# A change to a kernel

A Trainium2 kernel in Tile for eight cores. Each change is traced through the code before it is run; then its result is given, and at the end why.

## The inputs

From the reference program:

~~~python
D_MODEL = 2048
BATCH = 1
SEQ = 256
DEPTH = 1
CHUNK = 64
D_PLE = 256
FOX_HEAD_DIM = 64
FOX_WIDTH = D_MODEL // 2
FOX_HEADS = FOX_WIDTH // FOX_HEAD_DIM
Q_BLOCK = 128
SSD_HEAD_DIM = 64
SSD_WIDTH = D_MODEL // 2
SSD_HEADS = SSD_WIDTH // SSD_HEAD_DIM
SSD_GROUPS = 2
SSD_STATE = 128
SSD_CONV = 4
SSD_CONV_DIM = SSD_WIDTH + 2 * SSD_GROUPS * SSD_STATE
MIX_WIDTH = FOX_WIDTH + SSD_WIDTH
IN_SPLITS = [
    FOX_WIDTH,
    FOX_WIDTH,
    FOX_WIDTH,
    FOX_HEADS,
    SSD_WIDTH,
    SSD_GROUPS * SSD_STATE,
    SSD_GROUPS * SSD_STATE,
    SSD_WIDTH,
    SSD_HEADS,
]
IN_COLS = int(sum(IN_SPLITS))
D_FF = 5632
FFN_CONV = 3
EPS = 1e-6
kernel_name = "hybrid_fox_ssd_convffn_ple"
_drawn_inputs = setup_float32
def setup_float32(seed: int = 0) -> dict:
    key = jax.random.key(0)
    ks = jax.random.split(key, 24)
    f32 = jnp.float32
    def nrm(k, shape, scale):
        return jax.random.normal(k, shape, f32) * scale
    def gain(k, shape):
        return 1.0 + 0.05 * jax.random.normal(k, shape, f32)
    dt0 = jnp.exp(jax.random.uniform(ks[8], (DEPTH, SSD_HEADS), f32,
                                     np.log(1e-3).astype(np.float32), np.log(1e-1).astype(np.float32)))
    dt_bias = dt0 + jnp.log(-jnp.expm1(-dt0))
    return {
        "x": jax.random.normal(ks[0], (BATCH, SEQ, D_MODEL), f32),
        "p": jax.random.normal(ks[1], (DEPTH, BATCH, SEQ, D_PLE), f32),
        "mix_norm_w": gain(ks[2], (DEPTH, D_MODEL)),
        "w_in": nrm(ks[3], (DEPTH, D_MODEL, IN_COLS), D_MODEL ** -0.5),
        "fox_forget_bias": jax.random.uniform(ks[4], (DEPTH, FOX_HEADS), f32, 1.0, 4.0),
        "ssd_conv_w": nrm(ks[5], (DEPTH, SSD_CONV, SSD_CONV_DIM), SSD_CONV ** -0.5),
        "ssd_conv_b": nrm(ks[6], (DEPTH, SSD_CONV_DIM), 0.02),
        "ssd_dt_bias": dt_bias,
        "ssd_A_log": jnp.log(jax.random.uniform(ks[7], (DEPTH, SSD_HEADS), f32, 1.0, 16.0)),
        "ssd_D": gain(ks[9], (DEPTH, SSD_HEADS)),
        "ssd_norm_w": gain(ks[10], (DEPTH, SSD_WIDTH)),
        "w_out": nrm(ks[11], (DEPTH, MIX_WIDTH, D_MODEL), MIX_WIDTH ** -0.5),
        "ffn_norm_w": gain(ks[12], (DEPTH, D_MODEL)),
        "w_gate_up": nrm(ks[13], (DEPTH, D_MODEL, 2 * D_FF), D_MODEL ** -0.5),
        "ffn_conv_w": nrm(ks[14], (DEPTH, FFN_CONV, D_FF), FFN_CONV ** -0.5),
        "ffn_conv_b": nrm(ks[15], (DEPTH, D_FF), 0.02),
        "w_down": nrm(ks[16], (DEPTH, D_FF, D_MODEL), D_FF ** -0.5),
        "ple_norm_w": gain(ks[17], (DEPTH, D_MODEL)),
        "w_ple_gate": nrm(ks[18], (DEPTH, D_MODEL, D_MODEL), D_MODEL ** -0.5),
        "w_ple_proj": nrm(ks[19], (DEPTH, D_PLE, D_MODEL), D_PLE ** -0.5),
        "final_norm_w": gain(ks[20], (D_MODEL,)),
    }
def setup_float32(seed=0):
    import zlib
    import numpy as np
    out = dict(_drawn_inputs(seed))
    spreads = {}
    factors = {'ssd_conv_b': 3.428, 'ffn_conv_b': 6.964, 'ple_norm_w': 8.0}
    for name, (base, spread) in spreads.items():
        noise = np.random.default_rng([zlib.crc32(name.encode()), seed]).standard_normal(out[name].shape)
        drawn = base * np.exp(spread * noise) if base else spread * noise
        out[name] = __import__('jax').numpy.asarray(drawn.astype(out[name].dtype))
    for name, factor in factors.items():
        out[name] = (out[name] * factor).astype(out[name].dtype)
    return out
def setup_inputs():
    return {k: jnp.asarray(v).astype(jnp.bfloat16) for k, v in setup_float32(0).items()}
~~~

## The kernel

This version passes the check below.

~~~python
from contextlib import ExitStack
from concourse import mybir
import concourse.bass as bass
ALU = mybir.AluOpType
AF = mybir.ActivationFunctionType
AX = mybir.AxisListType
AXES = ("core_a", "core_b", "hbm")
EPS = 1e-6
NEG = -1e30
DEPTH = 5
CS = (0, 128, 384)
def input_shard_spec():
    return {
        "fox_forget_bias": (None, AXES),
        "ssd_dt_bias": (None, AXES),
        "ssd_A_log": (None, AXES),
        "ssd_D": (None, AXES),
        "ssd_norm_w": (None, AXES),
        "w_out": (None, None, AXES),
        "ffn_norm_w": (None, AXES),
        "ffn_conv_w": (None, None, AXES),
        "ffn_conv_b": (None, AXES),
        "w_down": (None, None, AXES),
        "ple_norm_w": (None, AXES),
        "w_ple_gate": (None, None, AXES),
        "w_ple_proj": (None, None, AXES),
        "final_norm_w": (AXES,),
    }
class VF:
    def __init__(self, f):
        self.f = f
        self.b = f[:].bitcast(mybir.dt.bfloat16)
    def __getitem__(self, i):
        return self.b[i]
def kernel(tc, ins, outs):
    nc = tc.nc
    bf = mybir.dt.bfloat16
    f32 = mybir.dt.float32
    out = outs[0]
    V, S, G, T = nc.vector, nc.scalar, nc.gpsimd, nc.tensor
    pid = nc.partition_id()
    grp = pid // 4
    groups = [list(range(8))]
    with tc.sbuf_pool(name="w", bufs=1) as W, tc.sbuf_pool(name="wk", bufs=2) as K2, \
            tc.sbuf_pool(name="wk1", bufs=1) as K1, \
            tc.psum_pool(name="mm", bufs=5) as PM, tc.psum_pool(name="mx", bufs=3) as PX, ExitStack() as es:
        E = es.enter_context(tc.sbuf_pool(name="early", bufs=1))
        win = ins["w_in"][0].rearrange("(k p) c -> p k c", p=128)
        xv = ins["x"][0].rearrange("(t p) d -> p t d", p=128)
        xt = E.tile([128, 2, 2048], bf, name="xt")
        nc.sync.dma_start(out=xt[:, 0, :], in_=xv[:, 0, :])
        pr = W.tile([16, 128], bf, name="pr")
        S.dma_start(out=pr[:], in_=ins["mix_norm_w"][0].rearrange("(a b) -> a b", b=128))
        wfd = E.tile([128, 16, 4], bf, name="wfd")
        def const(name, dt, base, fill, pattern, cm, op):
            c = W.tile([128, 128], dt, name=name)
            G.memset(c[:], base)
            G.affine_select(out=c[:], in_=c[:], pattern=pattern, compare_op=op, fill=fill, base=0,
                            channel_multiplier=cm)
            return c
        idb = const("idb", bf, 0.0, 1.0, [[-1, 128]], 1, ALU.not_equal)
        mhalf = W.tile([128, 1], f32, name="mhalf")
        G.memset(mhalf[:], -0.5)
        idf = const("idf", f32, 0.0, 1.0, [[-1, 128]], 1, ALU.not_equal)
        cbz = W.tile([128, 512], bf, name="cbz")
        V.memset(cbz[:], 0.0)
        on_h = W.tile([128, 128], bf, name="on_h")
        V.memset(on_h[:], 0.5)
        hp = W.tile([128, 4, 2], bf, name="hp")
        cvr = E.tile([4, 512], bf, name="cvr")
        pr2 = W.tile([5, 128], bf, name="pr2")
        fcr = E.tile([4, 768], bf, name="fcr")
        cw = ins["ssd_conv_w"][0]
        cb = ins["ssd_conv_b"]
        offs = {
            "xs": pid * 128 + 3088, "B": grp * 128 + 4112, "C": grp * 128 + 4368,
            "z": pid * 128 + 4624, "k": pid * 128 + 1024, "q": pid * 128, "v": pid * 128 + 2048,
        }
        wi = {}
        for n in ("xs", "B", "C", "z", "k", "q", "v"):
            wi[n] = E.tile([128, 16, 128], bf, name="wi_" + n)
            nc.sync.dma_start(out=wi[n][:], in_=win[:, :, bass.ds(offs[n], 128)])
            if n == "xs":
                nc.sync.dma_start(out=wfd[:, :, 0:2], in_=win[:, :, bass.ds(pid * 2 + 3072, 2)])
                nc.sync.dma_start(out=wfd[:, :, 2:4], in_=win[:, :, bass.ds(pid * 2 + 5648, 2)])
                for i, p in enumerate(("fox_forget_bias", "ssd_dt_bias")):
                    nc.sync.dma_start(out=hp[:, i, :], in_=ins[p][0].partition_broadcast(128))
            elif n == "B":
                for i, p in enumerate(("ssd_A_log", "ssd_D")):
                    nc.sync.dma_start(out=hp[:, 2 + i, :], in_=ins[p][0].partition_broadcast(128))
                for a, m, o in ((0, 128, pid * 128), (128, 384, grp * 128 + 1024)):
                    nc.sync.dma_start(out=cvr[:, a:a + m], in_=cw[:, bass.ds(o, m)])
            elif n == "C":
                for a, m, o in ((0, 128, pid * 128), (128, 384, grp * 128 + 1024)):
                    nc.sync.dma_start(out=cbz[0:1, a:a + m], in_=cb[:, bass.ds(o, m)])
                nc.sync.dma_start(out=pr2[4:5, :], in_=ins["ssd_norm_w"][0:1, :])
            elif n == "z":
                nc.sync.dma_start(out=pr2[0:2, :], in_=ins["ffn_norm_w"][0].rearrange("(a b) -> a b", b=128))
                nc.sync.dma_start(out=pr2[2:4, :], in_=ins["ple_norm_w"][0].rearrange("(a b) -> a b", b=128))
            elif n == "k":
                nc.sync.dma_start(out=fcr[0:3, 0:704], in_=ins["ffn_conv_w"][0])
                nc.sync.dma_start(out=fcr[3:4, 0:704], in_=ins["ffn_conv_b"][0:1, :])
        nc.sync.dma_start(out=xt[:, 1, :], in_=xv[:, 1, :])
        xo = W.tile([128, 2, 256], bf, name="xo")
        nc.sync.dma_start(out=xo[:], in_=xv[:, :, bass.ds(pid * 256, 256)])
        chain = []
        def wload(out, in_):
            d = nc.sync.dma_start(out=out, in_=in_)
            if len(chain) >= DEPTH:
                tc.add_manual_dep(d.ins, chain[-DEPTH].ins.name,
                                  mybir.DependencyInfo(mybir.DependencyClass.Sync, mybir.DependencyReason.DATA), reason="prefetch depth")
            chain.append(d)
        wo = W.tile([128, 16, 256], bf, name="wo")
        wov = ins["w_out"][0].rearrange("(k p) c -> p k c", p=128)
        for h in range(8):
            wload(wo[:, 2 * h:2 * h + 2, :], wov[:, 2 * h:2 * h + 2, :])
        wgu = W.tile([128, 16, 2, 704], bf, name="wgu")
        wguv = ins["w_gate_up"][0].rearrange("(k p) c -> p k c", p=128)
        for g in range(2):
            for c in range(16):
                wload(wgu[:, c, g, :], wguv[:, c, bass.ds(pid * 704 + g * 5632, 704)])
        wd = W.tile([128, 8, 6, 256], bf, name="wd")
        V.memset(wd[64:128, :, 5, :], 0.0)
        wdv = ins["w_down"][0].rearrange("(r q) c -> r q c", q=704)
        for r in range(8):
            for a, b in ((0, 3), (3, 5)):
                wload(wd[:, r, a:b, :], wdv[r, a * 128:b * 128, :].rearrange("(k p) c -> p k c", p=128))
        wload(wd[0:64, :, 5, :], wdv[:, 640:704, :].rearrange("r p c -> p r c"))
        pt = W.tile([128, 2, 256], bf, name="pt")
        wload(pt[:], ins["p"][0, 0].rearrange("(t p) d -> p t d", p=128))
        wpp = W.tile([128, 2, 256], bf, name="wpp")
        wload(wpp[:], ins["w_ple_proj"][0].rearrange("(k p) c -> p k c", p=128))
        fnb = W.tile([128, 256], bf, name="fnb")
        wload(fnb[:], ins["final_norm_w"][:].partition_broadcast(128))
        tri = const("tri", f32, 1.0, 0.0, [[1, 128]], -1, ALU.is_ge)
        mkl = const("mkl", bf, 0.0, NEG, [[1, 128]], -1, ALU.is_ge)
        mkq = const("mkq", bf, 0.0, NEG, [[-1, 128]], 1, ALU.is_ge)
        sgt = const("sgt", f32, 1.0, 0.0, [[-1, 128]], 1, ALU.is_gt)
        onf = W.tile([128, 128], f32, name="onf")
        V.memset(onf[:], 1.0)
        oc2 = W.tile([128, 1], bf, name="oc2")
        V.memset(oc2[:], 1.0 / 2048)
        oc1 = W.tile([128, 1], bf, name="oc1")
        V.memset(oc1[:], 1.0 / 1024)
        uc = W.tile([128, 3, 259], bf, name="uc")
        V.memset(uc[:, :, 0:3], 0.0)
        gs = W.tile([128, 6, 258], bf, name="gs")
        V.memset(gs[:], 0.0)
        prT = W.tile([128, 32], f32, name="prT")
        ps = PX.tile([128, 32], bf, name="px")
        T.transpose(ps[:, 0:16], pr[:], idb[0:16, 0:16])
        V.tensor_copy(prT[:, 0:16], ps[:, 0:16])
        mixw, ffw, plw, sdw = prT[:, 0:16], prT[:, 16:18], prT[:, 18:20], prT[:, 20:21]
        ssq = W.tile([128, 2], f32, name="ssq")
        rsc = W.tile([128, 2], f32, name="rsc")
        hT = E.tile([128, 16, 256], bf, name="hT")
        rsb = W.tile([128, 2, 128], f32, name="rsb")
        junk = E.tile([128, 2048], bf, name="junk")
        def xprep(t):
            tsl = slice(t * 128, t * 128 + 128)
            for g in range(4):
                ps = PM.tile([128, 4, 128], bf, name="pm")
                for k in range(4):
                    kk = 4 * g + k
                    T.transpose(ps[:, k, :], xt[:, t, kk * 128:(kk + 1) * 128], idb[:])
                V.tensor_tensor(out=hT[:, 4 * g:4 * g + 4, tsl], in0=ps[:],
                                in1=mixw[:, 4 * g:4 * g + 4].unsqueeze(2).to_broadcast([128, 4, 128]), op=ALU.mult)
            S.activation(junk[:], xt[:, t, :], AF.Square, accum_out=ssq[:, t:t + 1])
            V.tensor_scalar(ssq[:, t:t + 1], ssq[:, t:t + 1], 1.0 / 2048, EPS, ALU.mult, ALU.add)
            G.tensor_tensor(out=rsc[:, t:t + 1], in0=ssq[:, t:t + 1], in1=mhalf[:], op=ALU.pow)
            ps = PX.tile([128, 128], f32, name="px")
            T.matmul(ps[:], rsc[:, t:t + 1].to_broadcast([128, 128]), idf[:], start=True, stop=True)
            S.copy(rsb[:, t, :], ps[:])
        def rs(t, n):
            return rsb[:, t, :].unsqueeze(1).to_broadcast([128, n, 128])
        z4 = W.tile([128, 2, 4], f32, name="z4")
        sp = W.tile([128, 2, 4], f32, name="sp")
        e4 = W.tile([128, 2, 4], f32, name="e4")
        dA = W.tile([128, 2, 2], f32, name="dA")
        Ah = W.tile([128, 2], f32, name="Ah")
        hb = hp[:, 0:2, :].rearrange("p a b -> p (a b)")
        def gates(t):
            ps = PX.tile([128, 4], f32, name="px")
            for k in range(16):
                T.matmul(ps[:], hT[:, k, t * 128:t * 128 + 128], wfd[:, k, :], start=(k == 0), stop=(k == 15))
            V.scalar_tensor_tensor(z4[:, t, :], ps[:], rsc[:, t:t + 1], hb, ALU.mult, ALU.add)
            V.tensor_scalar(z4[:, t, 0:2], z4[:, t, 0:2], -1.0, None, ALU.mult)
            V.scalar_tensor_tensor(e4[:, t, :], z4[:, t, :], -1.0, z4[:, t, :], ALU.mult, ALU.max)
            S.activation(e4[:, t, :], e4[:, t, :], AF.Exp, scale=-1.0)
            if t == 0:
                S.activation(Ah[:], hp[:, 2, :], AF.Exp)
            S.activation(e4[:, t, :], e4[:, t, :], AF.Ln, bias=1.0)
            V.scalar_tensor_tensor(sp[:, t, :], z4[:, t, :], 0.0, e4[:, t, :], ALU.max, ALU.add)
            V.scalar_tensor_tensor(dA[:, t, :], sp[:, t, 2:4], -1.0, Ah[:], ALU.mult, ALU.mult)
        xprep(0)
        gates(0)
        ps = PX.tile([128, 32], bf, name="px")
        T.transpose(ps[:, 0:5], pr2[:], idb[0:5, 0:5])
        V.tensor_copy(prT[:, 16:21], ps[:, 0:5])
        cvc = W.tile([128, 3, 4], f32, name="cvc")
        ps = PX.tile([128, 3, 4], bf, name="px")
        for i in range(3):
            T.transpose(ps[:, i, :], cvr[:, CS[i]:CS[i] + 128], idb[0:4, 0:4])
        V.tensor_copy(cvc[:], ps[:])
        cdg = W.tile([128, 3, 4, 128], bf, name="cdg")
        for i in range(3):
            for k in range(4):
                V.tensor_scalar(cdg[:, i, k, :], idb[:], cvc[:, i, k:k + 1], 0.5, ALU.mult, ALU.mult)
        dcl = W.tile([128, 1], f32, name="dcl")
        V.tensor_copy(dcl[0:64, :], hp[0:64, 3, 0:1])
        V.tensor_copy(dcl[64:128, :], hp[64:128, 3, 1:2])
        ddg = W.tile([128, 128], bf, name="ddg")
        V.tensor_scalar(ddg[:], idb[:], dcl[:], None, ALU.mult)
        qT = W.tile([128, 2, 256], bf, name="qT")
        V.memset(qT[:], 0.0)
        kT = W.tile([128, 256], bf, name="kT")
        vn = W.tile([128, 2, 192], bf, name="vn")
        V.memset(vn[:, :, 64:128], 0.0)
        zh = W.tile([128, 256], f32, name="zh")
        def ends(ap):
            return ap.rearrange("p (a b) -> p a b", a=3)[:, 0:3:2, :]
        def in_proj(t):
            tsl = slice(t * 128, t * 128 + 128)
            ps = PM.tile([128, 4, 128], f32, name="pm")
            for i, n in enumerate(("xs", "B", "C")):
                for k in range(16):
                    T.matmul(ps[:, i, :], wi[n][:, k, :], hT[:, k, tsl], start=(k == 0), stop=(k == 15))
            V.tensor_tensor(out=uc[:, :, 3 + t * 128:131 + t * 128], in0=ps[:, 0:3, :], in1=rs(t, 3), op=ALU.mult)
            pz = {}
            for n in ("z", "k", "q", "v"):
                ps = pz[n] = PM.tile([128, 128], f32, name="pm")
                for k in range(16):
                    a, b = wi[n][:, k, :], hT[:, k, tsl]
                    if n == "v":
                        a, b = b, a
                    T.matmul(ps[:], a, b, start=(k == 0), stop=(k == 15))
                if n == "z":
                    V.scalar_tensor_tensor(zh[:, tsl], ps[:], 0.5, rsb[:, t, :], ALU.mult, ALU.mult)
                elif n == "k":
                    V.tensor_tensor(out=kT[:, tsl], in0=ps[:], in1=rsb[:, t, :], op=ALU.mult)
                elif n == "q":
                    for h in range(2):
                        hs = slice(64 * h, 64 * h + 64)
                        V.scalar_tensor_tensor(qT[hs, h, tsl], ps[hs, :], 0.125, rsb[hs, t, :], ALU.mult, ALU.mult)
                else:
                    V.tensor_scalar(ends(vn[:, t, :]), ps[:].rearrange("p (a b) -> p a b", a=2), rsc[:, t:t + 1], None,
                                    ALU.mult)
        xbc = W.tile([128, 3, 256], bf, name="xbc")
        xn = W.tile([128, 2, 192], bf, name="xn")
        V.memset(xn[:, :, 64:128], 0.0)
        pay = [VF(W.tile([128, 129], f32, name="pay%d" % t)) for t in range(2)]
        yev = [VF(W.tile([128, 8, 129], f32, name="yev%d" % t)) for t in range(2)]
        def bcol(ap):
            return ap.to_broadcast([128, 128])
        def fox(t):
            nk = t + 1
            sc = PX.tile([128, 2, 256], f32, name="px")
            for h in range(2):
                hs = slice(64 * h, 64 * h + 64)
                T.matmul(sc[:, h, 0:128 * nk], qT[:, h, t * 128:t * 128 + 128], kT[:, 0:128 * nk], start=True, stop=False)
                T.matmul(sc[:, h, 0:128], bcol(sp[:, 0, h:h + 1]), tri[:], start=False, stop=False)
                if t == 1:
                    T.matmul(sc[:, h, 128:256], bcol(sp[:, 0, h:h + 1]), onf[:], start=False, stop=False)
                    T.matmul(sc[:, h, 128:256], bcol(sp[:, 1, h:h + 1]), tri[:], start=False, stop=False)
                T.matmul(sc[:, h, t * 128:t * 128 + 128], idb[:], mkq[:], start=False, stop=True)
            nm = K2.tile([128, 2], f32, name="nm")
            V.tensor_reduce(nm[:], sc[:, :, 0:128 * nk], AX.X, ALU.max, negate=True)
            pe = K2.tile([128, 2, 256], bf, name="pe")
            sm = K2.tile([128, 2], f32, name="sm")
            for h in range(2):
                S.activation(pe[:, h, 0:128 * nk], sc[:, h, 0:128 * nk], AF.Exp, bias=nm[:, h:h + 1],
                             accum_out=sm[:, h:h + 1])
            V.reciprocal(sm[:], sm[:])
            for h in range(2):
                V.tensor_scalar(pe[:, h, 0:128 * nk], pe[:, h, 0:128 * nk], sm[:, h:h + 1], None, ALU.mult)
            pT = PX.tile([128, 2, 2, 128], bf, name="px")
            for h in range(2):
                for b in range(nk):
                    T.transpose(pT[:, h, b, :], pe[:, h, b * 128:(b + 1) * 128], idb[:])
            pTs = K1.tile([128, 2, 2, 128], bf, name="pTs")
            V.tensor_copy(pTs[:, :, 0:nk, :], pT[:, :, 0:nk, :])
            yp = PX.tile([128, 128], f32, name="px")
            for h in range(2):
                for b in range(nk):
                    T.matmul(yp[:], vn[:, b, 64 * h:64 * h + 128], pTs[:, h, b, :], start=(h == 0 and b == 0),
                             stop=(h == 1 and b == nk - 1))
            S.copy(pay[t][:, 0:128], yp[:])
        def ssd(t):
            tsl = slice(t * 128, t * 128 + 128)
            cv = PX.tile([128, 3, 128], f32, name="px")
            for i in range(3):
                for k in range(4):
                    T.matmul(cv[:, i, :], cdg[:, i, k, :], uc[:, i, t * 128 + k:t * 128 + k + 128], start=(k == 0), stop=False)
                T.matmul(cv[:, i, :], cbz[:, CS[i]:CS[i] + 128], on_h[:], start=False, stop=True)
            th = K2.tile([128, 3, 128], f32, name="th")
            S.activation(th[:], cv[:], AF.Tanh)
            V.scalar_tensor_tensor(xbc[:, :, tsl], th[:], 1.0, cv[:], ALU.add, ALU.mult)
            xp = PX.tile([128, 128], bf, name="px")
            T.transpose(xp[:], xbc[:, 0, tsl], idb[:])
            V.tensor_copy(ends(xn[:, t, :]), xp[:].rearrange("p (a b) -> p a b", a=2))
            ab = PX.tile([128, 4, 128], f32, name="px")
            for h in range(2):
                T.matmul(ab[:, h, :], bcol(dA[:, t, h:h + 1]), tri[:], start=True, stop=False)
                T.matmul(ab[:, h, :], idb[:], mkl[:], start=False, stop=True)
                if t == 1:
                    T.matmul(ab[:, 2 + h, :], bcol(dA[:, t, h:h + 1]), tri[:], start=True, stop=True)
            cl = PX.tile([128, 2, 2], f32, name="px")
            T.matmul(cl[:, 0, :], tri[:], dA[:, t, :], start=True, stop=True)
            if t == 1:
                T.matmul(cl[:, 1, :], sgt[:], dA[:, 0, :], start=True, stop=True)
            na = K2.tile([128, 2, 2], f32, name="na")
            V.tensor_scalar(na[:, 0, :], cl[:, 0, :], -1.0, None, ALU.mult)
            if t == 1:
                V.tensor_copy(na[:, 1, :], cl[:, 1, :])
            de = K1.tile([128, 4, 128], f32, name="de")
            for h in range(2):
                S.activation(de[:, h, :], ab[:, h, :], AF.Exp, bias=na[:, 0, h:h + 1])
                if t == 1:
                    S.activation(de[:, 2 + h, :], ab[:, 2 + h, :], AF.Exp, bias=na[:, 1, h:h + 1])
            gp = PX.tile([128, 2, 128], f32, name="px")
            T.matmul(gp[:, 0, :], xbc[:, 1, tsl], xbc[:, 2, tsl], start=True, stop=True)
            if t == 1:
                T.matmul(gp[:, 1, :], xbc[:, 1, 0:128], xbc[:, 2, tsl], start=True, stop=True)
            wm = K1.tile([128, 4, 128], bf, name="wm")
            for h in range(2):
                V.scalar_tensor_tensor(wm[:, h, :], de[:, h, :], sp[:, t, 2 + h:3 + h], gp[:, 0, :], ALU.mult, ALU.mult)
                if t == 1:
                    V.scalar_tensor_tensor(wm[:, 2 + h, :], de[:, 2 + h, :], sp[:, 0, 2 + h:3 + h], gp[:, 1, :],
                                           ALU.mult, ALU.mult)
            yp = PX.tile([128, 128], f32, name="px")
            T.matmul(yp[:], ddg[:], xbc[:, 0, tsl], start=True, stop=False)
            for h in range(2):
                hs = slice(64 * h, 64 * h + 128)
                if t == 1:
                    T.matmul(yp[:], xn[:, 0, hs], wm[:, 2 + h, :], start=False, stop=False)
                T.matmul(yp[:], xn[:, t, hs], wm[:, h, :], start=False, stop=(h == 1))
            tz = K2.tile([128, 128], f32, name="tz")
            S.activation(tz[:], zh[:, tsl], AF.Tanh)
            V.scalar_tensor_tensor(tz[:], tz[:], 1.0, zh[:, tsl], ALU.add, ALU.mult)
            yg = K2.tile([128, 128], f32, name="yg")
            V.tensor_tensor(out=yg[:], in0=yp[:], in1=tz[:], op=ALU.mult)
            V.tensor_scalar(pay[t][:, 128:256], yg[:], sdw, None, ALU.mult)
            sq = K2.tile([128, 128], bf, name="sqy")
            S.activation(sq[:], yg[:], AF.Square)
            ss = PX.tile([128, 1], f32, name="px")
            T.matmul(ss[:], sq[:], oc1[:], start=True, stop=True)
            V.tensor_scalar(pay[t].f[:, 128:129], ss[:], EPS / 8, None, ALU.add)
        def gather(dst, src, t):
            with tc.collective(replica_groups=groups, shared_outs=[dst.f[:]], sems=1, stream="s%d" % t) as cc:
                (recv,) = cc.sems
                inc = cc.remote_dma_broadcast_einops(dst.f[:], src.f[:], remote_sem=recv, repeat="R p f -> S p R f")
                cc.wait_inc(recv, inc, acquire=[dst.f[:]])
        def rstd_col(ev):
            st = K2.tile([128, 1], f32, name="st")
            V.tensor_reduce(st[:], ev.f[:, :, 128:129].rearrange("p r o -> p (r o)"), AX.X, ALU.add)
            G.tensor_tensor(out=st[:], in0=st[:], in1=mhalf[:], op=ALU.pow)
            return st
        def rstd_bc(st, name):
            ps = PX.tile([128, 128], f32, name="px")
            T.matmul(ps[:], bcol(st[:]), idf[:], start=True, stop=True)
            r = K2.tile([128, 128], f32, name=name)
            S.copy(r[:], ps[:])
            return r
        xoT = W.tile([128, 2, 256], bf, name="xoT")
        x1 = W.tile([128, 2, 256], f32, name="x1")
        hp1 = [VF(W.tile([128, 129], f32, name="hp1%d" % t)) for t in range(2)]
        def xres():
            ps = PX.tile([128, 2, 256], bf, name="px")
            for j in range(2):
                for t in range(2):
                    T.transpose(ps[:, j, t * 128:t * 128 + 128], xo[:, t, j * 128:j * 128 + 128], idb[:])
            V.tensor_copy(xoT[:], ps[:])
        def payload(dst, x, w):
            V.tensor_tensor(out=dst[:, 0:256].rearrange("p (j f) -> p j f", j=2), in0=x,
                            in1=w.unsqueeze(2).to_broadcast([128, 2, 128]), op=ALU.mult)
            sq = K2.tile([128, 2, 128], bf, name="sqx")
            S.activation(sq[:], x, AF.Square)
            ss = PX.tile([128, 1], f32, name="px")
            for j in range(2):
                T.matmul(ss[:], sq[:, j, :], oc2[:], start=(j == 0), stop=(j == 1))
            V.tensor_scalar(dst.f[:, 128:129], ss[:], EPS / 8, None, ALU.add)
        def out_proj(t):
            tsl = slice(t * 128, t * 128 + 128)
            st = rstd_col(yev[t])
            ps = PM.tile([128, 4, 128], f32, name="pm")
            for j in range(2):
                js = slice(128 * j, 128 * j + 128)
                for k in range(8):
                    T.matmul(ps[:, j, :], wo[:, k, js], yev[t][:, k, 0:128], start=(k == 0), stop=False)
                T.matmul(ps[:, j, :], idb[:], xoT[:, j, tsl], start=False, stop=True)
                for k in range(8):
                    T.matmul(ps[:, 2 + j, :], wo[:, 8 + k, js], yev[t][:, k, 128:256], start=(k == 0), stop=(k == 7))
            r = rstd_bc(st, "rs1")
            tm = K1.tile([128, 2, 128], f32, name="tm")
            V.tensor_tensor(out=tm[:], in0=ps[:, 2:4, :], in1=r[:].unsqueeze(1).to_broadcast([128, 2, 128]), op=ALU.mult)
            V.tensor_tensor(out=x1[:, :, tsl], in0=ps[:, 0:2, :], in1=tm[:], op=ALU.add)
            payload(hp1[t], x1[:, :, tsl], ffw)
        fcc = W.tile([128, 6, 4], f32, name="fcc")
        wtl = W.tile([128, 16, 128], bf, name="wtl")
        def ffn_params():
            ps = PX.tile([128, 6, 4], bf, name="px")
            for i in range(6):
                n = 128 if i < 5 else 64
                T.transpose(ps[0:n, i, :], fcr[:, i * 128:i * 128 + n], idb[0:4, 0:4])
            V.tensor_scalar(fcc[:, 0:5, :], ps[:, 0:5, :], 0.5, None, ALU.mult)
            V.tensor_scalar(fcc[0:64, 5, :], ps[0:64, 5, :], 0.5, None, ALU.mult)
        def tail_weights():
            for g in range(2):
                V.tensor_copy(wtl[:, :, 64 * g:64 * g + 64], wgu[:, :, g, 640:704])
        def gate_up(t, g):
            if g == 0:
                st = rstd_col(hev[t])
                self_r[t] = st
            def h(k):
                return hev[t][:, k // 2, (k % 2) * 128:(k % 2) * 128 + 128]
            gsl = slice(2 + t * 128, 130 + t * 128)
            tl = (3 * g, 3 * g + 1, 3 * g + 2)
            nu = 3 - g
            ps = PM.tile([128, 4, 128], f32, name="pm")
            for i, m in enumerate(tl):
                for k in range(16):
                    w = wgu[:, k, 0, m * 128:m * 128 + 128] if m < 5 else wtl[:, k, :]
                    T.matmul(ps[:, i, :], w, h(k), start=(k == 0), stop=(k == 15))
            if g == 0:
                self_r[t] = rstd_bc(self_r[t], "rs2")
            r = self_r[t]
            def rb(n):
                return r[:].unsqueeze(1).to_broadcast([128, n, 128])
            up = K2.tile([128, 3, 128], bf, name="up")
            V.tensor_tensor(out=gs[:, tl[0]:tl[0] + nu, gsl], in0=ps[:, 0:nu, :], in1=rb(nu), op=ALU.mult)
            if g == 1:
                V.tensor_tensor(out=gs[0:64, 5, gsl], in0=ps[0:64, 2, :], in1=r[0:64, :], op=ALU.mult)
                V.tensor_tensor(out=up[0:64, 2, :], in0=ps[64:128, 2, :], in1=r[64:128, :], op=ALU.mult)
            pu = PM.tile([128, 4, 128], f32, name="pm")
            for i in range(nu):
                m = tl[i]
                for k in range(16):
                    T.matmul(pu[:, i, :], wgu[:, k, 1, m * 128:m * 128 + 128], h(k), start=(k == 0), stop=(k == 15))
            cv = K2.tile([128, 3, 128], f32, name="cvf")
            for i, m in enumerate(tl):
                n = 128 if m < 5 else 64
                o = t * 128
                S.activation(cv[0:n, i, :], gs[0:n, m, o + 2:o + 130], AF.Identity, bias=fcc[0:n, m, 3:4],
                             scale=fcc[0:n, m, 2:3])
                for k in (1, 0):
                    V.scalar_tensor_tensor(cv[0:n, i, :], gs[0:n, m, o + k:o + k + 128], fcc[0:n, m, k:k + 1],
                                           cv[0:n, i, :], ALU.mult, ALU.add)
            th = K2.tile([128, 3, 128], f32, name="thf")
            sl = K2.tile([128, 3, 128], bf, name="s1")
            for p, a, b in ([(128, 0, 3)] if g == 0 else [(128, 0, 2), (64, 2, 3)]):
                S.activation(th[0:p, a:b, :], cv[0:p, a:b, :], AF.Tanh)
                V.scalar_tensor_tensor(sl[0:p, a:b, :], th[0:p, a:b, :], 1.0, cv[0:p, a:b, :], ALU.add, ALU.mult)
            V.tensor_tensor(out=up[:, 0:nu, :], in0=pu[:, 0:nu, :], in1=rb(nu), op=ALU.mult)
            for p, a, b in ([(128, 0, 3)] if g == 0 else [(128, 0, 2), (64, 2, 3)]):
                V.tensor_tensor(out=act[t][0:p, g, a:b, :], in0=up[0:p, a:b, :], in1=sl[0:p, a:b, :], op=ALU.mult)
        self_r = {}
        def gather_act(t, g):
            with tc.collective(replica_groups=groups, shared_outs=[aev[t][g][:]], sems=1, stream="a%d" % g) as cc:
                (recv,) = cc.sems
                inc = cc.remote_dma_broadcast_einops(aev[t][g][:], act[t][:, g, :, :].rearrange("p i f -> p (i f)"),
                                                     remote_sem=recv, repeat="R p f -> S p R f")
                cc.wait_inc(recv, inc, acquire=[aev[t][g][:]])
        hp2 = [VF(W.tile([128, 129], f32, name="hp2%d" % t)) for t in range(2)]
        x2n = [W.tile([128, 256], f32, name="x2n%d" % t) for t in range(2)]
        def down(t):
            tsl = slice(t * 128, t * 128 + 128)
            ps = PM.tile([128, 2, 128], f32, name="pm")
            for j in range(2):
                for g in range(2):
                    for r in range(8):
                        for i in range(3):
                            T.matmul(ps[:, j, :], wd[:, r, 3 * g + i, 128 * j:128 * j + 128],
                                     aev[t][g][:, r, i * 128:i * 128 + 128],
                                     start=(g == 0 and r == 0 and i == 0), stop=(g == 1 and r == 7 and i == 2))
            x2 = K1.tile([128, 2, 128], f32, name="x2")
            V.tensor_tensor(out=x2[:], in0=ps[:], in1=x1[:, :, tsl], op=ALU.add)
            payload(hp2[t], x2[:], plw)
            ps = PX.tile([128, 256], f32, name="px")
            for j in range(2):
                T.transpose(ps[:, j * 128:j * 128 + 128], x2[:, j, :], idf[:])
            S.copy(x2n[t][:], ps[:])
        pjh = W.tile([128, 2, 256], f32, name="pjh")
        def ple_proj():
            pT = W.tile([128, 2, 256], bf, name="pT2")
            ps = PX.tile([128, 2, 256], bf, name="px")
            for j in range(2):
                for t in range(2):
                    T.transpose(ps[:, j, t * 128:t * 128 + 128], pt[:, t, j * 128:j * 128 + 128], idb[:])
            V.tensor_copy(pT[:], ps[:])
            for t in range(2):
                ps = PX.tile([128, 256], f32, name="px")
                for j in range(2):
                    T.matmul(ps[:], pT[:, j, t * 128:t * 128 + 128], wpp[:, j, :], start=(j == 0), stop=(j == 1))
                V.tensor_scalar(pjh[:, t, :], ps[:], 0.5, None, ALU.mult)
        pay4 = [VF(W.tile([128, 129], f32, name="pay4%d" % t)) for t in range(2)]
        def ple(t):
            st = rstd_col(pev[t])
            V.tensor_scalar(st[:], st[:], 0.5, None, ALU.mult)
            ps = PM.tile([128, 256], f32, name="pm")
            for k in range(16):
                T.matmul(ps[:], pev[t][:, k // 2, (k % 2) * 128:(k % 2) * 128 + 128], wpg[:, k, :],
                         start=(k == 0), stop=(k == 15))
            th = K1.tile([128, 256], f32, name="thp")
            S.activation(th[:], ps[:], AF.Tanh, scale=st[:])
            V.scalar_tensor_tensor(th[:], th[:], 1.0, pjh[:, t, :], ALU.add, ALU.mult)
            x3 = K1.tile([128, 256], f32, name="x3")
            V.tensor_tensor(out=x3[:], in0=th[:], in1=x2n[t][:], op=ALU.add)
            V.tensor_tensor(out=pay4[t][:, 0:256], in0=x3[:], in1=fnb[:], op=ALU.mult)
            ss = K2.tile([128, 1], f32, name="ss4")
            sq = K2.tile([128, 256], bf, name="sq4")
            S.activation(sq[:], x3[:], AF.Square, accum_out=ss[:])
            V.tensor_scalar(pay4[t].f[:, 128:129], ss[:], 1.0 / 2048, EPS / 8, ALU.mult, ALU.add)
        def final(t):
            st = rstd_col(oev[t])
            V.tensor_scalar(oev[t][:, 0:4, 0:256], oev[t][:, 0:4, 0:256], st[:], None, ALU.mult)
            V.tensor_scalar(oev[t][:, 4:8, 0:256], oev[t][:, 4:8, 0:256], st[:], None, ALU.mult)
            ov = out[0].rearrange("(t p) (r d) -> p t r d", p=128, r=8)
            nc.sync.dma_start(out=ov[:, t, :, :], in_=oev[t][:, :, 0:256])
        in_proj(0)
        ffn_params()
        ssd(0)
        fox(0)
        xres()
        gather(yev[0], pay[0], 0)
        out_proj(0)
        hev = [VF(W.tile([128, 8, 129], f32, name="hev0"))]
        gather(hev[0], hp1[0], 0)
        xprep(1)
        gates(1)
        in_proj(1)
        ssd(1)
        fox(1)
        gather(yev[1], pay[1], 1)
        es.close()
        L = es.enter_context(tc.sbuf_pool(name="late", bufs=1, reuse_waits="tile"))
        hev.append(VF(L.tile([128, 8, 129], f32, name="hev1")))
        act = [L.tile([128, 2, 3, 128], bf, name="act%d" % t) for t in range(2)]
        for t in range(2):
            G.memset(act[t][64:128, 1, 2, :], 0.0)
        aev = [[L.tile([128, 8, 384], bf, name="aev%d%d" % (t, g)) for g in range(2)] for t in range(2)]
        pev = yev
        oev = [VF(L.tile([128, 8, 129], f32, name="oev%d" % t)) for t in range(2)]
        wpg = L.tile([128, 16, 256], bf, name="wpg")
        wpgv = ins["w_ple_gate"][0].rearrange("(k p) c -> p k c", p=128)
        for h in range(8):
            wload(wpg[:, 2 * h:2 * h + 2, :], wpgv[:, 2 * h:2 * h + 2, :])
        gate_up(0, 0)
        tail_weights()
        out_proj(1)
        gather(hev[1], hp1[1], 1)
        gather_act(0, 0)
        gate_up(0, 1)
        gather_act(0, 1)
        ple_proj()
        gate_up(1, 0)
        gather_act(1, 0)
        gate_up(1, 1)
        gather_act(1, 1)
        down(0)
        gather(pev[0], hp2[0], 0)
        down(1)
        gather(pev[1], hp2[1], 1)
        ple(0)
        gather(oev[0], pay4[0], 0)
        ple(1)
        gather(oev[1], pay4[1], 1)
        final(0)
        final(1)
~~~

## The check

Each version is built for the chip and then run in the instruction-level simulator with its race detector on. The run must end, and the outputs must be finite and agree with the reference within bounds. A version can fail by a data race, a semaphore race, a deadlock, NaN or inf, wrong values, a read of memory that it has not written, or a refusal by the build. The simulator fills memory that was never written with NaN and refuses most reads of bytes that still belong to an earlier tile. Tile gives a tile its slot at its first write; tiles of one tag take their slots in the order in which the code first writes them, while other ready work may be reordered; a deadlock over slots is found when the kernel is built. The race detector takes semaphore waits and drains, with what follows from them, as order. Queue order serves between TensorE's matmuls and transposes, except in the row-tile case below; on another engine it does not order a compute instruction's write after an earlier compute instruction's read, whatever the distance. It also counts as data races, when nothing orders them, two engines on one PSUM bank and 32-partition quadrant, reads included; two matmuls from different row tiles of one tiling mode into one bank and quadrant; and two Pool instructions in which different Q7 cores both read or both write the same 16 partitions, the cores being counted from each operand's start partition. A wait on an engine's compute instruction covers its earlier compute instructions. Most reads of SBUF or PSUM bytes last written under another tensor's name are refused, padding included.

## Change 1, to the kernel above

~~~diff
--- before.py
+++ after.py
@@ -44,7 +44,8 @@
     with tc.sbuf_pool(name="w", bufs=1) as W, tc.sbuf_pool(name="wk", bufs=2) as K2, \
             tc.sbuf_pool(name="wk1", bufs=1) as K1, \
             tc.psum_pool(name="mm", bufs=5) as PM, tc.psum_pool(name="mx", bufs=3) as PX, ExitStack() as es:
-        E = es.enter_context(tc.sbuf_pool(name="early", bufs=1))
+        ee = ExitStack()
+        E = ee.enter_context(tc.sbuf_pool(name="early", bufs=1))
         win = ins["w_in"][0].rearrange("(k p) c -> p k c", p=128)
         xv = ins["x"][0].rearrange("(t p) d -> p t d", p=128)
         xt = E.tile([128, 2, 2048], bf, name="xt")
@@ -85,6 +86,7 @@
                 nc.sync.dma_start(out=wfd[:, :, 2:4], in_=win[:, :, bass.ds(pid * 2 + 5648, 2)])
                 for i, p in enumerate(("fox_forget_bias", "ssd_dt_bias")):
                     nc.sync.dma_start(out=hp[:, i, :], in_=ins[p][0].partition_broadcast(128))
+                nc.sync.dma_start(out=xt[:, 1, :], in_=xv[:, 1, :])
             elif n == "B":
                 for i, p in enumerate(("ssd_A_log", "ssd_D")):
                     nc.sync.dma_start(out=hp[:, 2 + i, :], in_=ins[p][0].partition_broadcast(128))
@@ -100,7 +102,6 @@
             elif n == "k":
                 nc.sync.dma_start(out=fcr[0:3, 0:704], in_=ins["ffn_conv_w"][0])
                 nc.sync.dma_start(out=fcr[3:4, 0:704], in_=ins["ffn_conv_b"][0:1, :])
-        nc.sync.dma_start(out=xt[:, 1, :], in_=xv[:, 1, :])
         xo = W.tile([128, 2, 256], bf, name="xo")
         nc.sync.dma_start(out=xo[:], in_=xv[:, :, bass.ds(pid * 256, 256)])
         chain = []
@@ -146,6 +147,7 @@
         V.memset(uc[:, :, 0:3], 0.0)
         gs = W.tile([128, 6, 258], bf, name="gs")
         V.memset(gs[:], 0.0)
+        es.enter_context(tc.manual_schedule(engines={mybir.EngineType.PE, mybir.EngineType.DVE, mybir.EngineType.Activation}))
         prT = W.tile([128, 32], f32, name="prT")
         ps = PX.tile([128, 32], bf, name="px")
         T.transpose(ps[:, 0:16], pr[:], idb[0:16, 0:16])
@@ -168,6 +170,7 @@
             S.activation(junk[:], xt[:, t, :], AF.Square, accum_out=ssq[:, t:t + 1])
             V.tensor_scalar(ssq[:, t:t + 1], ssq[:, t:t + 1], 1.0 / 2048, EPS, ALU.mult, ALU.add)
             G.tensor_tensor(out=rsc[:, t:t + 1], in0=ssq[:, t:t + 1], in1=mhalf[:], op=ALU.pow)
+        def xstat(t):
             ps = PX.tile([128, 128], f32, name="px")
             T.matmul(ps[:], rsc[:, t:t + 1].to_broadcast([128, 128]), idf[:], start=True, stop=True)
             S.copy(rsb[:, t, :], ps[:])
@@ -179,38 +182,39 @@
         dA = W.tile([128, 2, 2], f32, name="dA")
         Ah = W.tile([128, 2], f32, name="Ah")
         hb = hp[:, 0:2, :].rearrange("p a b -> p (a b)")
-        def gates(t):
-            ps = PX.tile([128, 4], f32, name="px")
-            for k in range(16):
-                T.matmul(ps[:], hT[:, k, t * 128:t * 128 + 128], wfd[:, k, :], start=(k == 0), stop=(k == 15))
-            V.scalar_tensor_tensor(z4[:, t, :], ps[:], rsc[:, t:t + 1], hb, ALU.mult, ALU.add)
-            V.tensor_scalar(z4[:, t, 0:2], z4[:, t, 0:2], -1.0, None, ALU.mult)
-            V.scalar_tensor_tensor(e4[:, t, :], z4[:, t, :], -1.0, z4[:, t, :], ALU.mult, ALU.max)
-            S.activation(e4[:, t, :], e4[:, t, :], AF.Exp, scale=-1.0)
-            if t == 0:
-                S.activation(Ah[:], hp[:, 2, :], AF.Exp)
-            S.activation(e4[:, t, :], e4[:, t, :], AF.Ln, bias=1.0)
-            V.scalar_tensor_tensor(sp[:, t, :], z4[:, t, :], 0.0, e4[:, t, :], ALU.max, ALU.add)
-            V.scalar_tensor_tensor(dA[:, t, :], sp[:, t, 2:4], -1.0, Ah[:], ALU.mult, ALU.mult)
-        xprep(0)
-        gates(0)
-        ps = PX.tile([128, 32], bf, name="px")
-        T.transpose(ps[:, 0:5], pr2[:], idb[0:5, 0:5])
-        V.tensor_copy(prT[:, 16:21], ps[:, 0:5])
+        def gates():
+            ps = PX.tile([128, 2, 4], f32, name="px")
+            for t in range(2):
+                for k in range(16):
+                    T.matmul(ps[:, t, :], hT[:, k, t * 128:t * 128 + 128], wfd[:, k, :], start=(k == 0), stop=(k == 15))
+            for t in range(2):
+                V.scalar_tensor_tensor(z4[:, t, :], ps[:, t, :], rsc[:, t:t + 1], hb, ALU.mult, ALU.add)
+            V.tensor_scalar(z4[:, :, 0:2], z4[:, :, 0:2], -1.0, None, ALU.mult)
+            V.scalar_tensor_tensor(e4[:], z4[:], -1.0, z4[:], ALU.mult, ALU.max)
+            S.activation(e4[:], e4[:], AF.Exp, scale=-1.0)
+            S.activation(Ah[:], hp[:, 2, :], AF.Exp)
+            S.activation(e4[:], e4[:], AF.Ln, bias=1.0)
+            V.scalar_tensor_tensor(sp[:], z4[:], 0.0, e4[:], ALU.max, ALU.add)
+            for t in range(2):
+                V.scalar_tensor_tensor(dA[:, t, :], sp[:, t, 2:4], -1.0, Ah[:], ALU.mult, ALU.mult)
         cvc = W.tile([128, 3, 4], f32, name="cvc")
-        ps = PX.tile([128, 3, 4], bf, name="px")
-        for i in range(3):
-            T.transpose(ps[:, i, :], cvr[:, CS[i]:CS[i] + 128], idb[0:4, 0:4])
-        V.tensor_copy(cvc[:], ps[:])
         cdg = W.tile([128, 3, 4, 128], bf, name="cdg")
-        for i in range(3):
-            for k in range(4):
-                V.tensor_scalar(cdg[:, i, k, :], idb[:], cvc[:, i, k:k + 1], 0.5, ALU.mult, ALU.mult)
         dcl = W.tile([128, 1], f32, name="dcl")
-        V.tensor_copy(dcl[0:64, :], hp[0:64, 3, 0:1])
-        V.tensor_copy(dcl[64:128, :], hp[64:128, 3, 1:2])
         ddg = W.tile([128, 128], bf, name="ddg")
-        V.tensor_scalar(ddg[:], idb[:], dcl[:], None, ALU.mult)
+        def ssd_params():
+            ps = PX.tile([128, 32], bf, name="px")
+            T.transpose(ps[:, 0:5], pr2[:], idb[0:5, 0:5])
+            V.tensor_copy(prT[:, 16:21], ps[:, 0:5])
+            ps = PX.tile([128, 3, 4], bf, name="px")
+            for i in range(3):
+                T.transpose(ps[:, i, :], cvr[:, CS[i]:CS[i] + 128], idb[0:4, 0:4])
+            V.tensor_copy(cvc[:], ps[:])
+            for i in range(3):
+                for k in range(4):
+                    V.tensor_scalar(cdg[:, i, k, :], idb[:], cvc[:, i, k:k + 1], 0.5, ALU.mult, ALU.mult)
+            V.tensor_copy(dcl[0:64, :], hp[0:64, 3, 0:1])
+            V.tensor_copy(dcl[64:128, :], hp[64:128, 3, 1:2])
+            V.tensor_scalar(ddg[:], idb[:], dcl[:], None, ALU.mult)
         qT = W.tile([128, 2, 256], bf, name="qT")
         V.memset(qT[:], 0.0)
         kT = W.tile([128, 256], bf, name="kT")
@@ -219,32 +223,28 @@
         zh = W.tile([128, 256], f32, name="zh")
         def ends(ap):
             return ap.rearrange("p (a b) -> p a b", a=3)[:, 0:3:2, :]
-        def in_proj(t):
-            tsl = slice(t * 128, t * 128 + 128)
-            ps = PM.tile([128, 4, 128], f32, name="pm")
-            for i, n in enumerate(("xs", "B", "C")):
-                for k in range(16):
-                    T.matmul(ps[:, i, :], wi[n][:, k, :], hT[:, k, tsl], start=(k == 0), stop=(k == 15))
-            V.tensor_tensor(out=uc[:, :, 3 + t * 128:131 + t * 128], in0=ps[:, 0:3, :], in1=rs(t, 3), op=ALU.mult)
-            pz = {}
-            for n in ("z", "k", "q", "v"):
-                ps = pz[n] = PM.tile([128, 128], f32, name="pm")
-                for k in range(16):
-                    a, b = wi[n][:, k, :], hT[:, k, tsl]
-                    if n == "v":
-                        a, b = b, a
-                    T.matmul(ps[:], a, b, start=(k == 0), stop=(k == 15))
-                if n == "z":
-                    V.scalar_tensor_tensor(zh[:, tsl], ps[:], 0.5, rsb[:, t, :], ALU.mult, ALU.mult)
-                elif n == "k":
-                    V.tensor_tensor(out=kT[:, tsl], in0=ps[:], in1=rsb[:, t, :], op=ALU.mult)
-                elif n == "q":
-                    for h in range(2):
-                        hs = slice(64 * h, 64 * h + 64)
-                        V.scalar_tensor_tensor(qT[hs, h, tsl], ps[hs, :], 0.125, rsb[hs, t, :], ALU.mult, ALU.mult)
-                else:
-                    V.tensor_scalar(ends(vn[:, t, :]), ps[:].rearrange("p (a b) -> p a b", a=2), rsc[:, t:t + 1], None,
-                                    ALU.mult)
+        def proj(n, t):
+            tsl = slice(t * 128, t * 128 + 128)
+            ps = PM.tile([128, 128], f32, name="pm")
+            for k in range(16):
+                a, b = wi[n][:, k, :], hT[:, k, tsl]
+                if n == "v":
+                    a, b = b, a
+                T.matmul(ps[:], a, b, start=(k == 0), stop=(k == 15))
+            if n in ("xs", "B", "C"):
+                V.tensor_tensor(out=uc[:, ("xs", "B", "C").index(n), 3 + t * 128:131 + t * 128], in0=ps[:],
+                                in1=rsb[:, t, :], op=ALU.mult)
+            elif n == "z":
+                V.scalar_tensor_tensor(zh[:, tsl], ps[:], 0.5, rsb[:, t, :], ALU.mult, ALU.mult)
+            elif n == "k":
+                V.tensor_tensor(out=kT[:, tsl], in0=ps[:], in1=rsb[:, t, :], op=ALU.mult)
+            elif n == "q":
+                for h in range(2):
+                    hs = slice(64 * h, 64 * h + 64)
+                    V.scalar_tensor_tensor(qT[hs, h, tsl], ps[hs, :], 0.125, rsb[hs, t, :], ALU.mult, ALU.mult)
+            else:
+                V.tensor_scalar(ends(vn[:, t, :]), ps[:].rearrange("p (a b) -> p a b", a=2), rsc[:, t:t + 1], None,
+                                ALU.mult)
         xbc = W.tile([128, 3, 256], bf, name="xbc")
         xn = W.tile([128, 2, 192], bf, name="xn")
         V.memset(xn[:, :, 64:128], 0.0)
@@ -252,7 +252,8 @@
         yev = [VF(W.tile([128, 8, 129], f32, name="yev%d" % t)) for t in range(2)]
         def bcol(ap):
             return ap.to_broadcast([128, 128])
-        def fox(t):
+        pes = {}
+        def fox_a(t):
             nk = t + 1
             sc = PX.tile([128, 2, 256], f32, name="px")
             for h in range(2):
@@ -273,6 +274,9 @@
             V.reciprocal(sm[:], sm[:])
             for h in range(2):
                 V.tensor_scalar(pe[:, h, 0:128 * nk], pe[:, h, 0:128 * nk], sm[:, h:h + 1], None, ALU.mult)
+            pes[t] = pe
+        def fox_b(t):
+            nk, pe = t + 1, pes[t]
             pT = PX.tile([128, 2, 2, 128], bf, name="px")
             for h in range(2):
                 for b in range(nk):
@@ -285,7 +289,7 @@
                     T.matmul(yp[:], vn[:, b, 64 * h:64 * h + 128], pTs[:, h, b, :], start=(h == 0 and b == 0),
                              stop=(h == 1 and b == nk - 1))
             S.copy(pay[t][:, 0:128], yp[:])
-        def ssd(t):
+        def conv(t):
             tsl = slice(t * 128, t * 128 + 128)
             cv = PX.tile([128, 3, 128], f32, name="px")
             for i in range(3):
@@ -295,9 +299,8 @@
             th = K2.tile([128, 3, 128], f32, name="th")
             S.activation(th[:], cv[:], AF.Tanh)
             V.scalar_tensor_tensor(xbc[:, :, tsl], th[:], 1.0, cv[:], ALU.add, ALU.mult)
-            xp = PX.tile([128, 128], bf, name="px")
-            T.transpose(xp[:], xbc[:, 0, tsl], idb[:])
-            V.tensor_copy(ends(xn[:, t, :]), xp[:].rearrange("p (a b) -> p a b", a=2))
+        sst = {}
+        def decay(t):
             ab = PX.tile([128, 4, 128], f32, name="px")
             for h in range(2):
                 T.matmul(ab[:, h, :], bcol(dA[:, t, h:h + 1]), tri[:], start=True, stop=False)
@@ -317,16 +320,33 @@
                 S.activation(de[:, h, :], ab[:, h, :], AF.Exp, bias=na[:, 0, h:h + 1])
                 if t == 1:
                     S.activation(de[:, 2 + h, :], ab[:, 2 + h, :], AF.Exp, bias=na[:, 1, h:h + 1])
+            sst[t] = {'de': de}
+        def zgate(t):
+            tsl = slice(t * 128, t * 128 + 128)
+            tz = K2.tile([128, 128], f32, name="tz")
+            S.activation(tz[:], zh[:, tsl], AF.Tanh)
+            V.scalar_tensor_tensor(tz[:], tz[:], 1.0, zh[:, tsl], ALU.add, ALU.mult)
+            sst[t]['tz'] = tz
+        def ssd_a(t):
+            tsl = slice(t * 128, t * 128 + 128)
+            de = sst[t]['de']
             gp = PX.tile([128, 2, 128], f32, name="px")
             T.matmul(gp[:, 0, :], xbc[:, 1, tsl], xbc[:, 2, tsl], start=True, stop=True)
             if t == 1:
                 T.matmul(gp[:, 1, :], xbc[:, 1, 0:128], xbc[:, 2, tsl], start=True, stop=True)
+            xp = PX.tile([128, 128], bf, name="px")
+            T.transpose(xp[:], xbc[:, 0, tsl], idb[:])
+            V.tensor_copy(ends(xn[:, t, :]), xp[:].rearrange("p (a b) -> p a b", a=2))
             wm = K1.tile([128, 4, 128], bf, name="wm")
             for h in range(2):
                 V.scalar_tensor_tensor(wm[:, h, :], de[:, h, :], sp[:, t, 2 + h:3 + h], gp[:, 0, :], ALU.mult, ALU.mult)
                 if t == 1:
                     V.scalar_tensor_tensor(wm[:, 2 + h, :], de[:, 2 + h, :], sp[:, 0, 2 + h:3 + h], gp[:, 1, :],
                                            ALU.mult, ALU.mult)
+            sst[t]['wm'] = wm
+        def ssd_b(t):
+            tsl = slice(t * 128, t * 128 + 128)
+            tz, wm = sst[t]['tz'], sst[t]['wm']
             yp = PX.tile([128, 128], f32, name="px")
             T.matmul(yp[:], ddg[:], xbc[:, 0, tsl], start=True, stop=False)
             for h in range(2):
@@ -334,16 +354,15 @@
                 if t == 1:
                     T.matmul(yp[:], xn[:, 0, hs], wm[:, 2 + h, :], start=False, stop=False)
                 T.matmul(yp[:], xn[:, t, hs], wm[:, h, :], start=False, stop=(h == 1))
-            tz = K2.tile([128, 128], f32, name="tz")
-            S.activation(tz[:], zh[:, tsl], AF.Tanh)
-            V.scalar_tensor_tensor(tz[:], tz[:], 1.0, zh[:, tsl], ALU.add, ALU.mult)
             yg = K2.tile([128, 128], f32, name="yg")
             V.tensor_tensor(out=yg[:], in0=yp[:], in1=tz[:], op=ALU.mult)
-            V.tensor_scalar(pay[t][:, 128:256], yg[:], sdw, None, ALU.mult)
             sq = K2.tile([128, 128], bf, name="sqy")
             S.activation(sq[:], yg[:], AF.Square)
+            V.tensor_scalar(pay[t][:, 128:256], yg[:], sdw, None, ALU.mult)
+            sst[t]['sq'] = sq
+        def ssd_c(t):
             ss = PX.tile([128, 1], f32, name="px")
-            T.matmul(ss[:], sq[:], oc1[:], start=True, stop=True)
+            T.matmul(ss[:], sst[t]['sq'][:], oc1[:], start=True, stop=True)
             V.tensor_scalar(pay[t].f[:, 128:129], ss[:], EPS / 8, None, ALU.add)
         def gather(dst, src, t):
             with tc.collective(replica_groups=groups, shared_outs=[dst.f[:]], sems=1, stream="s%d" % t) as cc:
@@ -516,22 +535,51 @@
             V.tensor_scalar(oev[t][:, 4:8, 0:256], oev[t][:, 4:8, 0:256], st[:], None, ALU.mult)
             ov = out[0].rearrange("(t p) (r d) -> p t r d", p=128, r=8)
             nc.sync.dma_start(out=ov[:, t, :, :], in_=oev[t][:, :, 0:256])
-        in_proj(0)
+        hev = [VF(W.tile([128, 8, 129], f32, name="hev0"))]
+        xprep(0)
+        proj("xs", 0)
+        xstat(0)
+        xprep(1)
+        gates()
+        proj("xs", 1)
+        xstat(1)
+        ssd_params()
+        proj("B", 0)
+        decay(0)
+        proj("B", 1)
+        proj("C", 0)
+        conv(0)
+        proj("C", 1)
+        decay(1)
         ffn_params()
-        ssd(0)
-        fox(0)
+        proj("z", 0)
+        ssd_a(0)
+        zgate(0)
+        conv(1)
+        proj("z", 1)
+        ssd_b(0)
+        zgate(1)
+        proj("k", 0)
+        ssd_c(0)
+        ssd_a(1)
+        proj("k", 1)
         xres()
+        proj("q", 0)
+        ssd_b(1)
+        fox_a(0)
+        proj("q", 1)
+        ssd_c(1)
+        proj("v", 0)
+        fox_b(0)
         gather(yev[0], pay[0], 0)
+        fox_a(1)
+        proj("v", 1)
+        fox_b(1)
+        gather(yev[1], pay[1], 1)
         out_proj(0)
-        hev = [VF(W.tile([128, 8, 129], f32, name="hev0"))]
         gather(hev[0], hp1[0], 0)
-        xprep(1)
-        gates(1)
-        in_proj(1)
-        ssd(1)
-        fox(1)
-        gather(yev[1], pay[1], 1)
-        es.close()
+        out_proj(1)
+        ee.close()
         L = es.enter_context(tc.sbuf_pool(name="late", bufs=1, reuse_waits="tile"))
         hev.append(VF(L.tile([128, 8, 129], f32, name="hev1")))
         act = [L.tile([128, 2, 3, 128], bf, name="act%d" % t) for t in range(2)]
@@ -544,18 +592,17 @@
         wpgv = ins["w_ple_gate"][0].rearrange("(k p) c -> p k c", p=128)
         for h in range(8):
             wload(wpg[:, 2 * h:2 * h + 2, :], wpgv[:, 2 * h:2 * h + 2, :])
+        gather(hev[1], hp1[1], 1)
         gate_up(0, 0)
+        gather_act(0, 0)
         tail_weights()
-        out_proj(1)
-        gather(hev[1], hp1[1], 1)
-        gather_act(0, 0)
         gate_up(0, 1)
         gather_act(0, 1)
-        ple_proj()
         gate_up(1, 0)
         gather_act(1, 0)
         gate_up(1, 1)
         gather_act(1, 1)
+        ple_proj()
         down(0)
         gather(pev[0], hp2[0], 0)
         down(1)
~~~

### Trace

1. Hunks in order.
 - `ee = ExitStack()` now owns pool `early`; `ee.close()` replaces `es.close()`.
 - The load of `xt[:, 1, :]` moves up into the `xs` branch.
 - `tc.manual_schedule(engines={PE, DVE, Activation})` is entered on `es` after the memset of `gs`.
 - `xprep` is split: the matmul into tag `px` and `S.copy(rsb[:, t, :], ps[:])` become `xstat(t)`.
 - `gates()` does both t in one `px` tile [128,2,4]; the set-up of `prT[:, 16:21]`, `cvc`, `cdg`, `dcl` and `ddg` becomes `ssd_params()`.
 - `in_proj` becomes `proj(n, t)`, one PM tile [128,128] per projection.
 - `fox` splits into `fox_a`/`fox_b`; `ssd` into `conv`, `decay`, `zgate`, `ssd_a`, `ssd_b`, `ssd_c`, with tiles passed through `pes` and `sst`.
 - The main sequence is reordered; `out_proj(1)` and the gathers move; `ple_proj` moves after `gate_up(1, 1)`.

2. Pool scoping. Tiles of E are `xt, wfd, cvr, fcr, wi_*, hT, junk`. Last uses: `fcr` in `ffn_params()`, `cvr` in `ssd_params()`, `wi`/`hT` in `proj("v", 1)`. All precede `ee.close()`. `L` opens after it with `reuse_waits="tile"`, as before, and is entered on `es`, so it closes ahead of the schedule context. Scoping closes here.

3. `xt[:, 1, :]` is written by the DMA in the `xs` iteration and first read by `xprep(1)`, later in code. The transposes and the Square read the name `xt`. This closes.

4. `gates()`. The `px` tile takes 2*4*4 = 32 bytes per partition, within a bank. Two groups of 16 matmuls, t=0 finished before t=1 starts, on disjoint columns. `start=True` for t=1 clears the bank's bits but not the data, and t=0 adds nothing afterwards. `rsc[:, 0:1]` and `rsc[:, 1:2]` are written by the Pool `pow` in `xprep(0)` and `xprep(1)`, both called earlier. `Ah` is written before the `dA` operations. No fault.

5. `decay` against a tag with one slot: `de` is in K1, `bufs=1`. `decay(0)` writes it, then `decay(1)` writes the next `de` before `ssd_a(0)` reads the first. Is this a cycle? Activation stops at `S.activation(de[:, h, :], ...)` of t=1 until the `wm` operations of `ssd_a(0)` have read the old `de`.
 - Those need `gp(0)` and the earlier `xp` copy. Both need `xbc` of t=0, made by `conv(0)`, whose Tanh precedes `decay(1)` on Activation.
 - `px` has three slots: `ab(1)` is held until the Exp; `cl(1)` is freed by the DVE writes of `na`; the `ffn_params` tile is freed by the DVE `fcc` writes. `gp(0)` and `xp(0)` can take the two freed slots from the free pool.
 - Nothing on Activation is called between `decay(1)` and the `wm` operations.
 So DVE reaches `wm`, releases `de`, and Activation continues. No cycle is printed.

6. Other passed tiles. `tz`, `yg`, `sqy`, `th`, `na`, `nm`, `pe`, `sm` are K2 with two slots and two generations within this stretch. `wm` has one slot: `ssd_a(0)`, then `ssd_b(0)` reads, then `ssd_a(1)` writes. `pTs`: `fox_b(0)` completes in code before `fox_b(1)`. `sst[t]` is created in `decay(t)` ahead of `zgate(t)`. These hold.

7. `proj` operands: who writes `rsb` before its first read? `proj` for `xs` executes
 `V.tensor_tensor(out=uc[:, ("xs", "B", "C").index(n), 3 + t * 128:131 + t * 128], in0=ps[:], in1=rsb[:, t, :], op=ALU.mult)`.
 Run by hand for the first call, t=0: output `uc[:, 0, 3:131]`, second input `rsb[:, 0, :]`, 128 fp32 columns.
 The only writer of `rsb` is `S.copy(rsb[:, t, :], ps[:])`, now inside `xstat(t)`. The declaration `rsb = W.tile([128, 2, 128], f32, name="rsb")` writes nothing, and there is no memset of it.

8. The order of calls is
 `xprep(0)`, `proj("xs", 0)`, `xstat(0)`, `xprep(1)`, `gates()`, `proj("xs", 1)`, `xstat(1)`.
 At `proj("xs", 0)` only `xprep(0)` has run, and its remaining body ends at the Pool `pow` into `rsc`. So the multiply comes before the copy that fills `rsb[:, 0, :]`. In the old code `xprep` contained that copy, so `in_proj` always came after it.

9. Could scheduling put the copy first after all? Dependences follow the traced order: the multiply reads `rsb`, then the copy writes it, so the edge is a write after a read and makes the copy wait for the multiply. That fixes the wrong order. DVE and Activation are moreover on the manual schedule. No loop brings an earlier generation: `rsb` is a single tile in W, and no earlier statement gives it data.

10. Same for t=1: `proj("xs", 1)` reads `rsb[:, 1, :]` before `xstat(1)`. Only half 0 has been written by then. From `proj("B", 0)` on, both halves are filled, and the remaining `proj` calls are ordered properly.

11. What follows from the read: `rsb` has no slot by any write before the multiply, and its bytes were never written under that name. If the bytes were simply taken, they would be NaN, passing into `uc` and through `conv`. The refusal of the read is met ahead of any NaN at an output. A slot obtained only at the first write, itself held behind the read, could also surface as a build stop; the printed lines do not show how the builder reports it.

12. Later places, briefly. `fox_a(1)` reads `kT` and `qT` of both blocks, after `proj("k", 1)` and `proj("q", 1)`. `fox_b(1)` reads `vn[:, 1, :]` after `proj("v", 1)`. `sdw` is read in `ssd_b` after `ssd_params()`. `xoT` is written in `xres()` before `out_proj`. `wtl` is first needed by `gate_up(0, 1)`, after `tail_weights()`. `pjh` is written by `ple_proj()` before `ple(0)`. All closed by order.

13. Weighing. The read of `rsb` by `proj("xs", 0)` is present on every schedule and comes near the start of the computation; the `de` reuse does not close into a cycle. The forecast is a refused read of memory nobody has written, with a stop over the missing slot, or NaN, as the less likely labels of the same fault.

Verdict before the run: it reads memory that it has not written, or goes out of bounds (chance of passing: 3 in 100).

### Result

The version read memory that it had not written, or went out of bounds.

~~~text
concourse.bass_interp.WorkerFailure: Worker process crashed during simulation: 1 (exit code 1), 2 (exit code 1), 3 (exit code 1), 4 (exit code 1), 5 (exit code 1), 6 (exit code 1), 7 (exit code 1), 8 (exit code 1)
Worker 1 raised RuntimeError: Attempt to read data for sbuf tensor rsb_278 (id: 45) accessed memory that's uninitialized
(The other workers' errors are in this exception's `raised`, and on stderr.)
~~~

## Trying a fix

Step 8 found it: worker 1's `rsb_278` (id 45) is the tile `rsb`, read by `proj("xs", 0)` ahead of `xstat(0)`; step 10 names the same slip for half 1. Both copies must precede their multiplies, so both pairs of calls are swapped.

~~~diff
--- before.py
+++ after.py
@@ -538,10 +538,10 @@
         hev = [VF(W.tile([128, 8, 129], f32, name="hev0"))]
         xprep(0)
+        xstat(0)
         proj("xs", 0)
-        xstat(0)
         xprep(1)
         gates()
+        xstat(1)
         proj("xs", 1)
-        xstat(1)
         ssd_params()
         proj("B", 0)
~~~

Each half of `rsb` is now copied before any `proj` reads it, and `rsc` is written before each `xstat`. No tile is added; only the px tile of `xstat` is written before the PM tile of `proj`. The failing version got through the build, so its slot order had no deadlock, and this swap opens none visible. What remains is a fault hidden behind the early stop, such as a race in the reordered gathers or the late pool. Chance of passing: 83 in 100.

The patched version passed the check.

The run confirms that the swapped calls end the refused read and that no other fault stops the check; the patched version was not run on a chip. The patch cures the fault for both halves. It gives up one overlap of the change: on the manually scheduled TensorE, the 16 `xs` matmuls of each half now follow the matmul of `xstat`, which waits for the Pool `pow`. The race that the forecast feared did not appear.

## Why change 1 failed

The deciding rule, that memory never written may as a rule not be read, comes from the check. Before the change `xprep` itself ended with the copy into `rsb`, so each `in_proj` was traced after it. By the code a chip would be harmed too (not run): the `xs` part of `uc`, `uc[:, 0, 3:259]`, would be scaled by stale bytes instead of the row factors, and nothing later recomputes it.

The trace in hindsight. The forecast was right, and by the real cause, found in steps 7 and 8. One detail of step 12 is false: `fox_a(1)` reads `kT` of both blocks but `qT` only of its own, `qT[:, h, t * 128:t * 128 + 128]`; the order it relies on still holds. The result settles the doubt of step 11: the build ended and the simulator refused the read, so neither a stop over the missing slot nor NaN came first. The second place, in step 10, was real in the code though the failing run did not reach it. The `de` reuse of step 5 stands unchanged in the patched version, which passed, and this bears out that it is no cycle.

To carry over. When a helper is split so that its last write becomes a separate call, list every reader of that buffer in the new call order and check that the write is called before the first of them, since Tile orders accesses as the code traces them.
